# A change to a kernel

A Trainium2 kernel in Tile. Each change is traced through the code before it is run; then its result is given, and at the end why.

## The inputs

From the reference program:

~~~python
D_MODEL = 1024
BATCH = 1
SEQ = 512
DEPTH = 2
N_MIXERS = 4
RMS_EPS = 1e-6
LN_EPS = 1e-5
NEG_INF = -1e30
BIG = 1e9
D_FF = -(-8 * D_MODEL // (3 * 256)) * 256
CONV_WIDTH = 31
NSA_HEAD_DIM = 64
NSA_HEADS = D_MODEL // NSA_HEAD_DIM
NSA_KV_GROUPS = 4
NSA_CMP_BLOCK = 32
NSA_CMP_STRIDE = 16
NSA_SLC_BLOCK = 64
NSA_TOP_N = 16
NSA_LOCAL_BLOCKS = 2
NSA_WINDOW = 512
NSA_Q_CHUNK = 32
NSA_PROJ = NSA_HEADS * NSA_HEAD_DIM + 6 * NSA_KV_GROUPS * NSA_HEAD_DIM + 3 * NSA_HEADS
ROPE_THETA = 500000.0
ROPE_DIMS = NSA_HEAD_DIM // 4
S5_GROUP = 16
S5_STATE = 64
S5_N_GROUPS = D_MODEL // S5_GROUP
POOL_WINDOWS = (2, 4, 8, 16)
POOL_GROUP = D_MODEL // len(POOL_WINDOWS)
kernel_name = 'hybrid_conv_nsa_s5_pool_trunk'
~~~

The reference program's inputs, by name, type and shape:

~~~text
x: float32 [1, 512, 1024]
positions: int32 [512]
norm_mix: float32 [2, 1024]
norm_ffn: float32 [2, 1024]
ffn_w_in: float32 [2, 1024, 5632]
ffn_w_out: float32 [2, 2816, 1024]
conv_w_in: float32 [1, 1024, 2048]
conv_b_in: float32 [1, 2048]
conv_w_dw: float32 [1, 31, 1024]
conv_b_dw: float32 [1, 1024]
conv_ln_g: float32 [1, 1024]
conv_ln_b: float32 [1, 1024]
conv_w_out: float32 [1, 1024, 1024]
nsa_w_in: float32 [1, 1024, 2608]
nsa_q_gain: float32 [1, 64]
nsa_k_gain: float32 [1, 3, 64]
nsa_cmp_pos: float32 [1, 2, 32, 64]
nsa_cmp_w1: float32 [1, 2, 2048, 64]
nsa_cmp_b1: float32 [1, 2, 64]
nsa_cmp_w2: float32 [1, 2, 64, 64]
nsa_w_out: float32 [1, 1024, 1024]
s5_lam_re: float32 [0, 64, 64]
s5_lam_im: float32 [0, 64, 64]
s5_log_step: float32 [0, 64]
s5_b_re: float32 [0, 64, 64, 16]
s5_b_im: float32 [0, 64, 64, 16]
s5_c_re: float32 [0, 64, 16, 64]
s5_c_im: float32 [0, 64, 16, 64]
s5_d: float32 [0, 1024]
s5_w_glu: float32 [0, 1024, 2048]
s5_b_glu: float32 [0, 2048]
pool_w: float32 [0, 4, 256, 256]
pool_scale: float32 [0, 1024]
~~~

## The kernel

This version passes the check below. Parts that the changes do not touch are left out, as marked.

~~~python
import math
from contextlib import ExitStack
import numpy as np
import concourse.bass as bass
import concourse.tile as tile
from concourse import mybir
from concourse._compat import with_exitstack
F32 = mybir.dt.float32
F32R = mybir.dt.float32r
BF16 = mybir.dt.bfloat16
I32 = mybir.dt.int32
AF = mybir.ActivationFunctionType
ALU = mybir.AluOpType
AX = mybir.AxisListType
PSUM = bass.MemoryType.PSUM
P = 128
T = 512
D = 1024
NK = 8
# ... lines 20 to 30 left out
VW = 448
# ... lines 32 to 42 left out
N_MASK = 0
N_VM = 128
N_SEL = N_VM + 256
N_E = N_SEL + 72
NNSA = N_E + 768
DVE_CONV = (0, 1, 4)
POOL_CONV = (2, 3)
PE_CONV = (5, 6, 7)
BAND_BUFS = 3
ACT_BANDS = 3
def _two_pi_pieces():
    rest, out = 2.0 * math.pi, []
    for _ in range(4):
# ... lines 56 to 58 left out
        out.append(piece)
        rest -= piece
    out.append(float(np.float32(rest)))
    return out
# ... lines 63 to 69 stand in the diff
    tp = ctx.enter_context(tc.tile_pool(name="tp", bufs=2))
    hx = [ExitStack()]
    hps = [hx[0].enter_context(tc.tile_pool(name="hp", bufs=1))]
    cnt = [0]
    def nm(s):
        cnt[0] += 1
        return f"{s}_{cnt[0]}"
    units = []
    def add(name, i, cols):
        units.append((A[name][i], cols))
# ... lines 80 to 104 left out
        add("nw_v3", i, 840)
        if i % 2:
            add("nw_v2", i // 2, 560)
# ... lines 108 to 114 stand in the diff
            return
        ap, cols = units[i]
# ... lines 117 to 139 stand in the diff
    nc.sync.dma_start(vec, A["vec"])
    x = [xp.tile([P, T], F32, tag=f"x{m}", name=f"x{m}") for m in range(NK)]
    for m in range(NK):
        nc.sync.dma_start(x[m], A["xT"][m])
        if m < 3:
            w_dma(m)
    wdw = cst.tile([P, NK * TAPS], F32, name="wdw")
    nc.gpsimd.dma_start(wdw, A["wdw"])
    cc = cst.tile([P, NCST], F32, name="cc")
    nc.gpsimd.dma_start(cc, A["cc"])
# ... lines 150 to 158 left out
    def mm3(ps, wh, wl, xh, xl, first, last):
        nc.tensor.matmul(ps, wh, xh, start=first, stop=False)
        nc.tensor.matmul(ps, wh, xl, start=False, stop=False)
        nc.tensor.matmul(ps, wl, xh, start=False, stop=last)
# ... lines 163 to 178 left out
    hh, hl = [None] * NK, [None] * NK
    def split_x(m, gcol):
        hh[m] = hps[0].tile([P, T], F32R, tag=f"hh{m}", name=nm(f"hh{m}"))
        hl[m] = hps[0].tile([P, T], F32R, tag=f"hl{m}", name=nm(f"hl{m}"))
        g = v(gcol + m)
        nc.scalar.activation(hh[m], x[m], AF.Copy, scale=g)
        nc.vector.scalar_tensor_tensor(hl[m], x[m], g, hh[m], ALU.mult, ALU.subtract)
    def sum_x(m, acc, eng=None):
        if m == 0:
            nc.scalar.activation(acc, x[m], AF.Square)
        else:
            sq = tp.tile([P, T], F32, tag="sq", name=nm("sq"))
            nc.scalar.activation(sq, x[m], AF.Square)
            (eng or nc.gpsimd).tensor_tensor(acc, acc, sq, ALU.add)
# ... lines 193 to 198 left out
        ps = pool.tile([P, T], F32, tag=tag, name=nm("ssq"))
# ... lines 200 to 204 left out
    def norm_b(r, pool, tag):
        ps2 = pool.tile([P, T], F32, tag=tag, name=nm("rbc"))
        for t in range(4):
            nc.tensor.matmul(ps2[:, t * P:(t + 1) * P], r[:, t:t + 1].to_broadcast([P, P]), ident,
                             start=True, stop=True)
# ... lines 210 to 234 stand in the diff
        with ExitStack() as cx:
            cp = cx.enter_context(tc.tile_pool(name="cp", bufs=1, side="right"))
            ct = cx.enter_context(tc.tile_pool(name="ct", bufs=2, side="right"))
            px = ExitStack()
            pm = px.enter_context(tc.tile_pool(name="pm", bufs=5, space=PSUM))
            pc = px.enter_context(tc.tile_pool(name="pc", bufs=2, space=PSUM))
            pa = px.enter_context(tc.tile_pool(name="pa", bufs=1, space=PSUM))
            u = [cp.tile([P, 32 + T], F32, tag=f"u{i}", name=f"u{i}") for i in range(NK)]
            for i in range(NK):
                nc.gpsimd.memset(u[i][:, :32], 0.0)
            vch = [t[:, 32:] for t in u]
            vt = [None] * NK
            npe = len(PE_CONV)
            wtab = cp.tile([P, npe, 2, 32], F32, name="wtab")
            nc.gpsimd.dma_start(wtab, A["wtab"])
            i64 = cp.tile([P, 64], F32, name="i64")
            nc.gpsimd.dma_start(i64, A["i64"])
            wth = cp.tile([P, npe, 2, 32], F32R, name="wth")
            wtl = cp.tile([P, npe, 2, 32], F32R, name="wtl")
            band = {}
            def make_band(n, eng):
                j, g = divmod(n, 2)
                b = []
                for s, w in ((0, wth), (1, wtl)):
                    t = cp.tile([P, 32, 64], F32R, tag=f"bd{s}", bufs=BAND_BUFS, name=f"bd{j}{g}{s}")
# ... lines 260 to 264 left out
            pss = [pm.tile([P, T], F32, tag="pm", name=nm("pp")) for _ in range(4)]
# ... lines 266 to 281 left out
                gr = ct.tile([P, T], F32, tag="A", bufs=3, name=f"gr{i}")
# ... lines 283 to 294 left out
            taps = []
            def conv_dve(chs, then):
                cs = {}
                def first(i):
                    def f():
                        cs[i] = pc.tile([P, T], F32, tag="pc", name=f"cv{i}")
                        nc.vector.tensor_scalar(cs[i], u[i][:, 2:2 + T], wtap(i, 0), v(V_BDW + i),
                                                ALU.mult, ALU.add)
                    return f
                def tap(i, j):
                    def f():
                        nc.vector.scalar_tensor_tensor(cs[i], u[i][:, 2 + j:2 + j + T], wtap(i, j), cs[i],
                                                       ALU.mult, ALU.add)
                        if j == TAPS - 1:
                            vt[i] = cs[i]
                            then(i)
                    return f
                taps.extend(first(i) for i in chs)
                taps.extend(tap(i, j) for j in range(1, TAPS) for i in chs)
            def fill(us):
                while us > 0.34 and taps:
                    taps.pop(0)()
                    us -= 0.68
            def conv_pool(i):
                c = cp.tile([P, T], F32, tag=f"cq{i}", name=f"cq{i}")
                nc.gpsimd.tensor_scalar(c, u[i][:, 2:2 + T], wtap(i, 0), v(V_BDW + i), ALU.mult, ALU.add)
                def part(j0, j1):
                    for j in range(j0, j1):
                        t = ct.tile([P, T], F32, tag="ptap", bufs=3, name=nm("ptap"))
                        nc.scalar.activation(t, u[i][:, 2 + j:2 + j + T], AF.Copy, scale=wtap(i, j))
# ... lines 325 to 328 left out
            def conv_pe_load(j, i):
                ups = []
                for g in range(2):
                    f = cp.tile([P, 272], F32, tag=f"uf{g}", bufs=2, name=f"uf{i}{g}")
                    nc.gpsimd.memset(f[:, :16], 0.0)
# ... lines 334 to 346 stand in the diff
                    uh, ul = ups[g]
                    for s in range(16):
                        a = slice(16 - s, 272 - s)
# ... lines 350 to 355 stand in the diff
                ce = ct.tile([P, 2, 256], F32, tag="B", bufs=3, name=f"ce{i}")
                for g in range(2):
                    nc.scalar.activation(ce[:, g, :], ps[:, g, :], AF.Identity, bias=v(V_BDW2 + 2 * i + g))
                c = cp.tile([P, 2, 256], F32, tag=f"c{j}", name=f"c{i}")
                for g in range(2):
                    for par in range(2):
                        nc.sync.dma_start(c[g * 64:g * 64 + 64, par, :], ce[par * 64:par * 64 + 64, g, :])
                vt[i] = c
            sh, st = {}, {}
            def ln_shift(chs):
                ps = pa.tile([P, T], F32, tag="pa", name="shift")
                for n, i in enumerate(chs):
                    nc.tensor.matmul(ps, onesb, vt[i], start=n == 0, stop=n == len(chs) - 1)
                s = ct.tile([P, T], F32, tag="s", name="s", bufs=1)
                nc.scalar.activation(s, ps, AF.Copy, scale=float(D / (128 * len(chs))))
                sh["s"] = s
            def ln_stat(i, first, last):
                if first:
                    st["m"] = pm.tile([P, T], F32, tag="pm", name="lnm")
                    st["q"] = pm.tile([P, T], F32, tag="pm", name="lnq")
                s = sh["s"]
                if i in PE_CONV:
                    nc.vector.tensor_tensor(vch[i].rearrange("p (t two) -> p two t", two=2), vt[i],
                                            s.rearrange("p (t two) -> p two t", two=2), ALU.subtract)
                else:
                    nc.vector.tensor_tensor(vch[i], vt[i], s, ALU.subtract)
                sq = ct.tile([P, T], F32, tag="A", bufs=3, name=f"lsq{i}")
                nc.scalar.activation(sq, vch[i], AF.Square)
                nc.tensor.matmul(st["m"], onesb, vch[i], start=first, stop=last)
                nc.tensor.matmul(st["q"], onesb, sq, start=first, stop=last)
            def keep(i):
                nc.scalar.activation(vch[i], vt[i], AF.Copy)
                vt[i] = vch[i]
            ups, pend = {}, None
            pool_parts = []
            def pool_run(n):
                while n and pool_parts:
                    part, j0 = pool_parts[0]
                    j1 = min(j0 + n, TAPS)
                    part(j0, j1)
                    n -= j1 - j0
                    if j1 == TAPS:
                        pool_parts.pop(0)
                    else:
                        pool_parts[0] = (part, j1)
            def after_glu(i):
                if i in POOL_CONV:
                    pool_parts.append((conv_pool(i), 1))
                if i in PE_CONV:
                    j = PE_CONV.index(i)
                    ups[j] = conv_pe_load(j, i)
                if i == DVE_CONV[1]:
# ... lines 408 to 454 stand in the diff
            mean = ct.tile([P, T], F32, tag="s", name="mean", bufs=1)
            nc.scalar.activation(mean, st["m"], AF.Copy)
# ... lines 457 to 459 left out
            nc.vector.tensor_tensor(var, st["q"], m2, ALU.subtract)
            nc.vector.tensor_scalar(var, var, 0.0, LN_EPS, ALU.max, ALU.add)
            for i in range(2):
                nc.vector.tensor_tensor(vch[i], vch[i], mean, ALU.subtract)
            rs = rsqrt(ct, var, P, T, "lnr")
# ... lines 465 to 485 stand in the diff
                nc.vector.tensor_tensor(x[m], x[m], ps, ALU.add)
                finish_x(m, V_NF0, acc)
# ... lines 488 to 497 stand in the diff
            def norm_2():
                box["R"] = norm_b(box["r"], pa, "pa")
            pss = proj_start(pm, "pm", hh, hl, {5: norm_1, 7: norm_2})
            R = box["R"]
            ah, al = [], []
            def act(f, pG, pU):
                g = ft.tile([P, T], F32, tag="g", name=nm("g"))
                nc.vector.tensor_tensor(g, pG, R, ALU.mult)
                nc.scalar.activation(g, g, AF.Silu)
                y = ft.tile([P, T], F32, tag="y", name=nm("y"))
                nc.vector.tensor_tensor(y, pU, R, ALU.mult)
                nc.vector.tensor_tensor(y, y, g, ALU.mult)
                h_ = fp.tile([P, T], F32R, tag=f"ah{f}", name=nm("ah"))
                l_ = fp.tile([P, T], F32R, tag=f"al{f}", name=nm("al"))
                nc.scalar.activation(h_, y, AF.Copy)
                nc.vector.tensor_tensor(l_, y, h_, ALU.subtract)
                ah.append(h_)
                al.append(l_)
            act(0, pss[0], pss[1])
            act(1, pss[2], pss[3])
            for f in range(2, NF):
                pG = proj_tile(pm, "pm")
                pU = proj_tile(pm, "pm")
                act(f, pG, pU)
            acc = new_acc() if gnext is not None else None
            for m in range(NK):
                ps = pm.tile([P, T], F32, tag="pm", name=nm("fo"))
# ... lines 525 to 536 left out
    def rope_tables():
        cosT = cst.tile([P, T], F32, name="cosT")
        sinT = cst.tile([P, T], F32, name="sinT")
        pos = tp.tile([P, T], I32, tag="sq", name="pos")
        nc.gpsimd.dma_start(pos, A["positions"].partition_broadcast(P))
        pf = tp.tile([P, T], F32, tag="sq", name="posf")
        n = tp.tile([P, T], F32, tag="sq", name="ropen")
# ... lines 544 to 558 left out
        return cosT, sinT
    def nsa(acc, cosT, sinT, gnext):
# ... lines 561 to 567 stand in the diff
        kst, klo, kcb, vcb = {}, {}, [], {}
# ... lines 569 to 585 stand in the diff
            y = rsqrt(C["p"], a, n, T, "qr", eng)
            yh = C["p"].tile([n, T], F32R, tag="qyh", name=nm("qyh"))
            yl = C["p"].tile([n, T], F32R, tag="qyl", name=nm("qyl"))
            nc.scalar.activation(yh, y, AF.Copy)
            nc.vector.tensor_tensor(yl, y, yh, ALU.subtract)
            return yh, yl
        def qk_norm(C, q, c, n, y, dst, pp, tag):
            bc = pp.tile([P, T], F32, tag=tag, name=nm("bc"))
            nc.tensor.matmul(bc, C["er"][:n, c, :], y[0], start=True, stop=False)
            nc.tensor.matmul(bc, C["er"][:n, c, :], y[1], start=False, stop=True)
            if dst is None:
                nc.vector.tensor_tensor(q, q, bc, ALU.mult)
            else:
# ... lines 599 to 609 stand in the diff
                t = kp.tile([P, 16, P], F32, tag="w1", name=f"w1_{c}{hf}", bufs=2)
                nc.gpsimd.memset(t, 0.0)
                for par in range(2):
# ... lines 613 to 658 stand in the diff
            nc.tensor.matmul(ps[:n], C["selr"][:, c, :n], sh_, start=first, stop=False)
            nc.tensor.matmul(ps[:n], C["selr"][:, c, :n], sl_, start=False, stop=last)
            t1 = kp.tile([P, T], F32, tag="t1", name=nm("t1"))
            nc.gpsimd.tensor_tensor(t1, rot, sinT, ALU.mult)
            nc.vector.tensor_tensor(q, q, cosT, ALU.mult)
            nc.vector.tensor_tensor(q, q, t1, ALU.add)
        def k_evac(c, ps):
            q = ap_.tile([P, T], F32, tag=f"kst{c}", name=nm("kraw"))
            nc.vector.tensor_tensor(q, ps, R, ALU.mult)
            ks.append(q)
            if c == 0:
                box["k"] = p2.tile([P, T], F32, tag="p2", name="ksq")
            box["kz", c] = post_1(q, V_KG + c // 2)
        def k_post(c):
            post_2(ks[c], box["kz", c], c, 12, box["k"], c == 0, c == 5)
        def q_evac(j, ps):
            q = op.tile([P, T], F32, tag=f"o{j}", name=nm("qraw"))
            nc.vector.tensor_tensor(q, ps, R, ALU.mult)
            oT.append(q)
            box["qz", j] = post_1(q, V_QG)
        def q_post(j):
            g, jj = divmod(j, 4)
            if jj == 0:
                box["q", g] = p2.tile([P, T], F32, tag="p2", name=nm("psq"))
# ... lines 683 to 706 stand in the diff
            pB = p2.tile([P, 2, 32], F32, tag="p2", name=nm("pB"))
            for q in range(16):
                nc.tensor.matmul(pA, w1[c, 0][:, q, :], kr[c][:, :, q, 0:32], start=q == 0, stop=q == 15)
            for q in range(16):
                nc.tensor.matmul(pB, w1[c, 1][:, q, :], kr[c][:, :, q, 2:34], start=q == 0, stop=q == 15)
            hb = kp.tile([P, 2, 32], F32, name=f"hb{c}")
            nc.vector.tensor_copy(hb, pB)
            hid = kp.tile([P, 2, 32], F32, name=f"hid{c}")
            nc.gpsimd.memset(hid, 0.0)
            cb = kp.tile([P, 1], F32, name=f"cb{c}")
            nc.vector.tensor_tensor(cb, pA[:, 0, 0:1], hb[:, 0, 31:32], ALU.add)
            nc.vector.tensor_tensor(cb, cb, v(V_CB + c), ALU.add)
            hv = hid[:, :, :31]
            nc.vector.scalar_tensor_tensor(hv, pA[:, :, 1:32], cb, hb[:, :, 0:31], ALU.add, ALU.add)
            t = kp.tile([P, 2, 31], F32, name=f"gt{c}")
# ... lines 722 to 727 left out
            box["hid", c] = hid
        def cmp_out(c):
            hid = box["hid", c]
            for a in range(2):
                pk = p2.tile([P, P], F32, tag="p2", name=nm("pk"))
# ... lines 733 to 740 left out
                else:
# ... lines 742 to 744 left out
                    for jj in range(2):
                        vm = kp.tile([P, P], F32, tag="vm", name=nm("vm"))
                        nc.vector.tensor_tensor(vm, pk, C["z"][:, N_VM + jj * 128:N_VM + jj * 128 + 128], ALU.mult)
                        vch_ = ap_.tile([P, P], F32R, name=f"vch{a}{jj}")
                        vcl_ = ap_.tile([P, P], F32R, name=f"vcl{a}{jj}")
                        nc.scalar.activation(vch_, vm, AF.Copy)
                        nc.vector.tensor_tensor(vcl_, vm, vch_, ALU.subtract)
                        vcb[a, jj] = (vch_, vcl_)
        k_evac(0, pss[0])
        k_evac(1, pss[1])
        for a in range(2):
            nc.vector.tensor_tensor(to_cmp(1, a), seq16(pss[2 + a]), seq16(R), ALU.mult)
        for c in range(2, 6):
            ps = proj_tile(px, "px")
# ... lines 759 to 764 left out
        ps = proj_tile(px, "px")
        k_post(5)
        box["ky"] = qk_rs(C, box["k"], 12, nc.vector)
        q_evac(0, ps)
        ps = proj_tile(px, "px")
        q_post(0)
# ... lines 771 to 778 stand in the diff
                    k_norm(c)
# ... lines 780 to 796 stand in the diff
                cmp_mlp(1)
            q_evac(j, ps)
        nrt = ap_.tile([P, 4], F32, name="nrt")
# ... lines 800 to 803 left out
        def v_mm(wn, pst, k0, n):
            wh, wl = wn
            for t in range(4):
                for k in range(k0, k0 + n):
                    c = slice((k - k0) * 280, (k - k0 + 1) * 280)
                    tk = slice(t * P, (t + 1) * P)
                    nc.tensor.matmul(pst[t], hh[k][:, tk], wh[:, c], start=k == 0, stop=False)
                    nc.tensor.matmul(pst[t], hh[k][:, tk], wl[:, c], start=False, stop=False)
                    nc.tensor.matmul(pst[t], hl[k][:, tk], wh[:, c], start=False, stop=k == NK - 1)
        def v_evac(hf, pst):
            br = 1 + hf
            for t in range(4):
# ... lines 816 to 818 left out
                nc.scalar.activation(vview(vh[br], t), src, AF.Copy, scale=r1)
                nc.vector.scalar_tensor_tensor(vview(vl[br], t), src, r1, vview(vh[br], t), ALU.mult, ALU.subtract)
# ... lines 821 to 825 left out
        for hf in range(2):
            psv[hf] = [px.tile([P, 280], F32, tag="px", name=nm("pv")) for _ in range(4)]
# ... lines 828 to 837 left out
            if hf == 0:
# ... lines 839 to 841 left out
                av = pool(cx, "av", 1, side="right", reuse_waits="tile")
                for br in (1, 2):
                    vh[br] = av.tile([P, 4 * VW + 64], F32R, name=f"vh{br}")
                    vl[br] = av.tile([P, 4 * VW + 64], F32R, name=f"vl{br}")
                    vf[br] = av.tile([P, VW + 64], F32, name=f"vf{br}")
                    nc.gpsimd.memset(vh[br].bitcast(F32), 0.0)
                    nc.gpsimd.memset(vl[br].bitcast(F32), 0.0)
                    nc.gpsimd.memset(vf[br], 0.0)
                gates = av.tile([P, 4, 48], F32, name="gates")
            wn = next_w()
# ... lines 852 to 859 left out
        ppx.close()
        sx = ExitStack()
        rw = dict(reuse_waits="tile")
        qp = pool(sx, "qp", 2, side="right", **rw)
        q3 = pool(sx, "q3", 2, **rw)
        pm = pool(sx, "apm", 1, space=PSUM, **rw)
        pS = pool(sx, "apS", 3, space=PSUM, **rw)
        pT = pool(sx, "apT", 3, space=PSUM, **rw)
        pO = pool(sx, "apO", 1, space=PSUM, **rw)
        qst, pcT = {}, {}
# ... lines 870 to 884 stand in the diff
                    qst[j, par] = S
            def scores(jj):
                q = oT[2 * p + jj]
                ps = pm.tile([P, 4, 64], F32, tag="pm", name=nm("psc"))
                for t in range(4):
                    nc.tensor.matmul(ps[:, t, :], q[:, t * P:(t + 1) * P], kcb[a], start=True, stop=True)
# ... lines 891 to 903 stand in the diff
                    .unsqueeze(2).to_broadcast([P, 4, 4, 32]), ALU.mult)
                l = qp.tile([P, 16], F32, tag="cl", name=nm("cl"))
                nc.vector.tensor_reduce(l, s3, AX.X, ALU.add)
                nc.vector.tensor_scalar(l, l, 0.5, None, ALU.max)
                nc.vector.reciprocal(l, l)
                r0 = 2 * (p % 2)
                gv = gates[:, :, 8 * a:8 * a + 8].rearrange("p t (h r) -> p t r h", h=2)[:, :, r0:r0 + 2, :]
                lv = l.rearrange("p (t j h) -> p t j h", t=4, j=2)
                nc.vector.tensor_tensor(lv, lv, gv, ALU.mult)
                nc.vector.tensor_tensor(s3, s3, l.unsqueeze(2).to_broadcast([P, 16, 32]), ALU.mult)
            def trans():
                pt = pm.tile([P, T], F32, tag="pm", name=nm("pct"))
                for t in range(4):
                    nc.tensor.transpose(pt[:, t * P:(t + 1) * P], sc[:, t].rearrange("p j n -> p (j n)"), ident)
                ph = q3.tile([P, T], F32R, tag="pch", name=nm("pch"))
                pl = q3.tile([P, T], F32R, tag="pcl", name=nm("pcl"))
# ... lines 920 to 926 stand in the diff
            U = dict(j=j, par=par, br=br)
            U["P"] = q3.tile([P, 1280], F32, tag="Pm", name=nm("Pm"))
# ... lines 929 to 931 left out
        def scores(U, t):
            j, par, br = U["j"], U["par"], U["br"]
            a, r = divmod(j, 4)
            g = 2 * a + par
            h = 4 * g + r
            stk, ks_, kl = qst[j, par], kst[br, g], klo[br, a]
            lo = slice(par * 64, par * 64 + 64)
            w = P * (t + 1)
            n = max(w, 256)
            tq = slice(t * P, (t + 1) * P)
            mx, sm = U["mx"][:, t:t + 1], U["sm"][:, t:t + 1]
            ps = pS.tile([P, T], F32, tag="S", name=nm("S"))
            nc.tensor.matmul(ps[:, :n], stk[:, tq], ks_[:, :n], start=True, stop=False)
            nc.tensor.matmul(ps[:, :n], stk[lo, tq], kl[lo, :n], start=False, stop=False)
            nc.tensor.matmul(ps[:, t * P:w], idb, mskb, start=False, stop=True)
            nc.vector.tensor_reduce(mx, ps[:, :w], AX.X, ALU.max)
            nc.vector.tensor_scalar(mx, mx, -SCALE, None, ALU.mult)
            Pt = U["P"][:, offs(t):offs(t) + w]
            nc.scalar.activation(Pt, ps[:, :w], AF.Exp, bias=mx, scale=SCALE, accum_out=sm)
            def weigh():
                nc.vector.reciprocal(sm, sm)
                nc.gpsimd.tensor_scalar(Pt, Pt, sm, gates[:, t, br * 16 + h:br * 16 + h + 1], ALU.mult, ALU.mult)
            return weigh
# ... lines 955 to 961 left out
            pt = pT.tile([P, T], F32, tag="T", name=nm("T"))
            for t in range(kc, 4):
                o = offs(t) + P * kc
                nc.tensor.transpose(pt[:, (t - kc) * P:(t - kc + 1) * P], U["P"][:, o:o + P], ident)
# ... lines 966 to 972 left out
        def values(U, kc):
            j, par, br = U["j"], U["par"], U["br"]
            a, r = divmod(j, 4)
            first = par == 0 and br == 1
            last = par == 1 and br == 2
# ... lines 978 to 998 left out
        us = [(j, par, br) for j in range(8) for par in range(2) for br in (1, 2)]
        N = len(us)
        fill_ = []
        U = {}
        for n in range(N + 2):
# ... lines 1004 to 1008 left out
            if S:
                w3 = scores(U[n], 3)
                w2 = scores(U[n], 2)
# ... lines 1012 to 1039 left out
        with ExitStack() as sx:
            po = pool(sx, "apo", 8, space=PSUM, **rw)
# ... lines 1042 to 1044 left out
            for j in range(NK):
                h_ = ohp.tile([P, T], F32R, name=nm("oh"))
                l_ = ohp.tile([P, T], F32R, name=nm("ol"))
# ... lines 1048 to 1052 left out
                ps = proj_tile(po, "po", oh, ol)
# ... lines 1054 to 1079 left out
    for jj in range(2):
        for par in range(2):
# ... lines 1082 to 1084 left out
def _layout(a):
# ... lines 1086 to 1089 left out
    def cols(v):
# ... lines 1091 to 1112 left out
    bd = f["conv_b_dw"][0].reshape(NK, 2, 64)
# ... lines 1114 to 1144 left out
    fs, fi, o8, o6 = [], [], [], []
# ... lines 1146 to 1160 left out
    for hf in range(2):
        z = np.concatenate([kv[1 + hf][1], gt[:, hf * 24:hf * 24 + 24]], 1).reshape(NK, P, 280).transpose(1, 0, 2)
        v3 += [z[:, 0:3].reshape(P, 840), z[:, 3:6].reshape(P, 840)]
        v2.append(z[:, 6:].reshape(P, 560))
# ... lines 1165 to 1171 left out
    o["cw2"] = f["nsa_cmp_w2"][0]
    ps = f["nsa_cmp_pos"][0].transpose(2, 0, 1)
    o["cpos"] = np.concatenate([ps, ps], 0)
    return {k: np.ascontiguousarray(x) for k, x in o.items()}
def kernel(**inputs):
    import concourse.bacc as bacc
    from concourse.bass_utils import run_bass_kernel_spmd
    nc = bacc.Bacc("TRN2", target_bir_lowering=False, num_devices=1)
    arrays = _layout(inputs)
# ... lines 1181 to 1187 stand in the diff
    return np.ascontiguousarray(got.reshape(D, T).T).reshape(1, T, D)
~~~

## The check

Each version is built for the chip and then run in the instruction-level simulator with its race detector on. The run must end, and the outputs must be finite and agree with the reference within bounds. A version can fail by a data race, a semaphore race, a deadlock, NaN or inf, wrong values, a read of memory that it has not written, or a refusal by the build. The simulator fills memory that was never written with NaN and refuses most reads of bytes that still belong to an earlier tile. Tile gives a tile its slot at its first write; tiles of one tag take their slots in the order in which the code first writes them, while other ready work may be reordered; a deadlock over slots is found when the kernel is built. The race detector takes semaphore waits and drains, with what follows from them, as order. Queue order serves between TensorE's matmuls and transposes, except in the row-tile case below; on another engine it does not order a compute instruction's write after an earlier compute instruction's read, whatever the distance. It also counts as data races, when nothing orders them, two engines on one PSUM bank and 32-partition quadrant, reads included; two matmuls from different row tiles of one tiling mode into one bank and quadrant; and two Pool instructions in which different Q7 cores both read or both write the same 16 partitions, the cores being counted from each operand's start partition. A wait on an engine's compute instruction covers its earlier compute instructions. Most reads of SBUF or PSUM bytes last written under another tensor's name are refused, padding included.

## Change 1, to the kernel above

~~~diff
--- before.py
+++ after.py
@@ -63,7 +63,6 @@
 @with_exitstack
 def trunk(ctx: ExitStack, tc: tile.TileContext, A, out):
     nc = tc.nc
-    ctx.enter_context(tc.manual_schedule())
     cst = ctx.enter_context(tc.tile_pool(name="cst", bufs=1))
     xp = ctx.enter_context(tc.tile_pool(name="xp", bufs=1))
     wp = ctx.enter_context(tc.tile_pool(name="wp", bufs=3))
@@ -108,7 +107,7 @@
     for i in range(8):
         add("nw_o", i, 1024)
     add_ffn(1)
-    raws, split = {}, {}
+    raws, split, los = {}, {}, set()
     state = {"next": 0}
     def w_dma(i):
         if i in raws or i >= len(units):
@@ -117,23 +116,30 @@
         t = wp.tile([P, 1024], F32, tag="wr", name=f"wr{i}")
         nc.sync.dma_start(t[:, :cols], ap)
         raws[i] = t
-    def w_split(i):
+    def w_hi(i):
         if i in split or i >= len(units):
             return
         w_dma(i)
         cols = units[i][1]
-        r = raws[i]
         hi = wp.tile([P, 1024], F32R, tag="wh", name=f"wh{i}", bufs=2)
         lo = wp.tile([P, 1024], F32R, tag="wl", name=f"wl{i}", bufs=2)
-        nc.scalar.activation(hi[:, :cols], r[:, :cols], AF.Copy)
-        nc.vector.tensor_tensor(lo[:, :cols], r[:, :cols], hi[:, :cols], ALU.subtract)
+        nc.scalar.activation(hi[:, :cols], raws[i][:, :cols], AF.Copy)
         split[i] = (hi, lo)
-    def next_w(look=1):
+    def w_lo(i=None):
+        i = state["next"] if i is None else i
+        if i in los or i >= len(units):
+            return
+        cols = units[i][1]
+        hi, lo = split[i]
+        nc.vector.tensor_tensor(lo[:, :cols], raws[i][:, :cols], hi[:, :cols], ALU.subtract)
+        los.add(i)
+    def next_w():
         i = state["next"]
+        w_hi(i)
+        w_lo(i)
         state["next"] += 1
-        for k in range(i, i + look + 1):
-            w_split(k)
-        for k in range(i, i + look + 3):
+        w_hi(i + 1)
+        for k in range(i, i + 4):
             w_dma(k)
         return split[i]
     vec = cst.tile([P, NVEC], F32, name="vec")
@@ -210,25 +216,36 @@
         R = tp.tile([P, T], F32, tag="Rb", name=nm("Rb"), bufs=1)
         nc.scalar.activation(R, ps2, AF.Copy)
         return R
-    def proj_start(pool, tag, xh, xl, hooks):
+    def proj_start(pool, tag, xh, xl, hooks=None, pre=None):
+        hooks = hooks or {}
         pss = [pool.tile([P, T], F32, tag=tag, name=nm("pp")) for _ in range(4)]
+        if pre:
+            pre(0)
         for i in range(4):
             wh, wl = next_w()
             for k2 in range(2):
                 k = 2 * i + k2
+                if pre and k + 1 < NK:
+                    pre(k + 1)
                 for m in range(4):
                     c = slice(k2 * T + m * P, k2 * T + (m + 1) * P)
                     mm3(pss[m], wh[:, c], wl[:, c], xh[k], xl[k], k == 0, k == NK - 1)
+                if k2 == 0:
+                    w_lo()
                 if k in hooks:
                     hooks[k]()
         return pss
-    def proj_tile(pool, tag, xh=None, xl=None):
+    def proj_tile(pool, tag, xh=None, xl=None, mid=None):
         xh, xl = xh or hh, xl or hl
         ps = pool.tile([P, T], F32, tag=tag, name=nm("pp"))
         wh, wl = next_w()
         for k in range(NK):
             c = slice(k * P, (k + 1) * P)
             mm3(ps, wh[:, c], wl[:, c], xh[k], xl[k], k == 0, k == NK - 1)
+            if k == 3:
+                w_lo()
+                if mid:
+                    mid()
         return ps
     def conv_module():
         acc = new_acc()
@@ -334,13 +351,18 @@
                     for par in range(2):
                         nc.sync.dma_start(f[par * 64:par * 64 + 64, 16:],
                                           u[i][g * 64:g * 64 + 64, 32 + 256 * par:288 + 256 * par])
+                    ups.append(f)
+                return ups
+            def conv_pe_split(i, fs):
+                ups = []
+                for g, f in enumerate(fs):
                     h_ = cp.tile([P, 272], F32R, tag=f"uh{g}", bufs=2, name=f"uh{i}{g}")
                     l_ = cp.tile([P, 272], F32R, tag=f"ul{g}", bufs=2, name=f"ul{i}{g}")
                     nc.scalar.activation(h_, f, AF.Copy)
                     nc.vector.tensor_tensor(l_, f, h_, ALU.subtract)
                     ups.append((h_, l_))
                 return ups
-            def conv_pe(j, i, ups):
+            def conv_pe(j, i, ups, mid):
                 ps = pa.tile([P, 2, 256], F32, tag="pa", name=f"cpe{i}")
                 for g in range(2):
                     bh, bl = band[j, g]
@@ -350,6 +372,8 @@
                         m = slice(2 * s, 2 * s + 2)
                         mm3(ps[:, g, :], bh[:, m, :].rearrange("p a b -> p (a b)"),
                             bl[:, m, :].rearrange("p a b -> p (a b)"), uh[:, a], ul[:, a], s == 0, s == 15)
+                        if s % 8 == 7:
+                            mid()
                     n = 2 * j + g + BAND_BUFS
                     if n < 2 * npe:
                         make_band(n, nc.vector)
@@ -408,47 +432,47 @@
                     conv_dve(DVE_CONV[:2], keep)
                 if i in DVE_CONV[2:]:
                     conv_dve((i,), lambda i: None)
+            def bg(us):
+                def f():
+                    fill(us)
+                    pool_run(2)
+                return f
             for i in range(2, NK):
-                pA = proj_tile(pm, "pm")
+                bg(0.5)()
+                pA = proj_tile(pm, "pm", mid=bg(1.0))
                 if i == 2:
                     R = norm_b(r, pa, "pa")
                     glu(0, pss[0], pss[1])
                     glu(1, pss[2], pss[3])
                     after_glu(0)
                     after_glu(1)
-                    fill(1.5)
                 else:
                     glu(i - 1, *pend)
                     after_glu(i - 1)
-                    fill(2.0)
-                pool_run(4)
-                pG = proj_tile(pm, "pm")
-                fill(4.0)
-                pool_run(4)
+                    bg(1.3)()
+                pG = proj_tile(pm, "pm", mid=bg(2.0))
+                if i - 1 in PE_CONV:
+                    j = PE_CONV.index(i - 1)
+                    ups[j] = conv_pe_split(i - 1, ups[j])
                 pend = (pA, pG)
                 if i - 2 in PE_CONV:
                     j = PE_CONV.index(i - 2)
-                    conv_pe(j, i - 2, ups[j])
-                    fill(6.0)
-                    pool_run(8)
+                    fill(4.0)
+                    conv_pe(j, i - 2, ups[j], bg(2.0))
             glu(NK - 1, *pend)
             after_glu(NK - 1)
-            fill(2.0)
-            first = True
-            for j in range(npe - 2, npe):
-                if j == npe - 2:
-                    ln_shift(DVE_CONV[:2])
-                    ln_stat(DVE_CONV[0], True, False)
-                    ln_stat(DVE_CONV[1], False, False)
-                    ln_stat(PE_CONV[0], False, False)
-                conv_pe(j, PE_CONV[j], ups[j])
-                fill(8.0)
-                pool_run(8)
-            for i in POOL_CONV:
-                pool_run(100)
+            bg(3.0)()
+            conv_pe(npe - 2, PE_CONV[-2], ups[npe - 2], bg(3.0))
+            ups[npe - 1] = conv_pe_split(PE_CONV[-1], ups[npe - 1])
+            conv_pe(npe - 1, PE_CONV[-1], ups[npe - 1], bg(3.0))
+            while len(taps) > 8 or pool_parts:
+                bg(4.0)()
+            ln_shift(DVE_CONV[:2])
+            ln_stat(DVE_CONV[0], True, False)
+            ln_stat(DVE_CONV[1], False, False)
+            for i in PE_CONV + POOL_CONV:
+                fill(1.0)
                 ln_stat(i, False, False)
-            for j in range(npe - 2, npe):
-                ln_stat(PE_CONV[j], False, False)
             fill(1000)
             for n, i in enumerate(DVE_CONV[2:]):
                 ln_stat(i, False, n == len(DVE_CONV) - 3)
@@ -465,21 +489,22 @@
             px.close()
             po = cx.enter_context(tc.tile_pool(name="po", bufs=6, space=PSUM, reuse_waits="tile"))
             ah, al = [], []
-            for i in range(NK):
+            def ln_out(i):
                 if i > 1:
                     nc.vector.tensor_tensor(vch[i], vch[i], mean, ALU.subtract)
                 nc.vector.tensor_tensor(vch[i], vch[i], rs, ALU.mult)
                 y = ct.tile([P, T], F32, tag="A", bufs=3, name=f"lny{i}")
                 nc.scalar.activation(y, vch[i], AF.Silu, scale=v(V_LNG + i), bias=v(V_LNB + i))
                 if i % 4 == 0:
-                    ah4, al4 = (cp.tile([P, 4, T], F32R, tag=f"bd{s}", bufs=BAND_BUFS, name=f"a{s}{i}")
-                                for s in range(2))
-                h_, l_ = ah4[:, i % 4, :], al4[:, i % 4, :]
+                    box["a4"] = [cp.tile([P, 4, T], F32R, tag=f"bd{s}", bufs=BAND_BUFS, name=f"a{s}{i}")
+                                 for s in range(2)]
+                h_, l_ = (z[:, i % 4, :] for z in box["a4"])
                 nc.scalar.activation(h_, y, AF.Copy)
                 nc.vector.tensor_tensor(l_, y, h_, ALU.subtract)
                 ah.append(h_)
                 al.append(l_)
-            pss = proj_start(po, "po", ah, al, {})
+            box = {}
+            pss = proj_start(po, "po", ah, al, pre=ln_out)
             acc = new_acc()
             for m in range(NK):
                 ps = pss[m] if m < 4 else proj_tile(po, "po", ah, al)
@@ -488,10 +513,10 @@
         return acc
     def ffn(acc, gnext):
         with ExitStack() as cx:
-            fp = cx.enter_context(tc.tile_pool(name="fp", bufs=1, side="right"))
-            ft = cx.enter_context(tc.tile_pool(name="ft", bufs=2, side="right"))
-            pm = cx.enter_context(tc.tile_pool(name="fpm", bufs=6, space=PSUM))
-            pa = cx.enter_context(tc.tile_pool(name="fpa", bufs=2, space=PSUM))
+            fp = cx.enter_context(tc.tile_pool(name="fp", bufs=1, side="right", reuse_waits="tile"))
+            ft = cx.enter_context(tc.tile_pool(name="ft", bufs=2, side="right", reuse_waits="tile"))
+            pm = cx.enter_context(tc.tile_pool(name="fpm", bufs=6, space=PSUM, reuse_waits="tile"))
+            pa = cx.enter_context(tc.tile_pool(name="fpa", bufs=2, space=PSUM, reuse_waits="tile"))
             box = {}
             def norm_1():
                 box["r"] = norm_a(acc, pa, "pa")
@@ -561,7 +586,7 @@
         cx = ExitStack()
         def pool(cxx, name, bufs, **kw):
             return cxx.enter_context(tc.tile_pool(name=name, bufs=bufs, **kw))
-        ap_ = pool(cx, "ap", 1, side="right")
+        ap_ = pool(cx, "ap", 1, side="right", reuse_waits="tile")
         idb = ap_.tile([P, P], BF16, name="idb")
         nc.scalar.activation(idb, ident, AF.Copy)
         mskb = ap_.tile([P, P], BF16, name="mskb")
@@ -569,17 +594,18 @@
         rot_n = [0]
         def consts(p, n, nc_):
             z = p.tile([P, NNSA], F32, name=nm("cn"))
-            nc.gpsimd.dma_start(z, A["cn"])
+            nc.sync.dma_start(z, A["cn"])
             selr = p.tile([P, 6, 12], F32R, name=nm("selr"))
-            nc.scalar.activation(selr, z[:, N_SEL:N_SEL + 72].rearrange("p (a b) -> p a b", a=6), AF.Copy)
             er = p.tile([n, nc_, P], F32R, name=nm("er"))
-            nc.scalar.activation(er, z[:n, N_E:N_E + nc_ * P].rearrange("p (a b) -> p a b", a=nc_), AF.Copy)
+            def split_c():
+                nc.scalar.activation(selr, z[:, N_SEL:N_SEL + 72].rearrange("p (a b) -> p a b", a=6), AF.Copy)
+                nc.scalar.activation(er, z[:n, N_E:N_E + nc_ * P].rearrange("p (a b) -> p a b", a=nc_), AF.Copy)
             rots = []
             for i in range(2):
                 r_ = p.tile([P, T], F32, name=nm("rot"))
                 nc.gpsimd.memset(r_, 0.0)
                 rots.append(r_)
-            return dict(z=z, selr=selr, er=er, rots=rots, p=p)
+            return dict(z=z, selr=selr, er=er, rots=rots, p=p, split=split_c)
         def qk_rs(C, ps, n, eng):
             a = C["p"].tile([n, T], F32, tag="qa", name=nm("qa"))
             nc.vector.tensor_scalar(a, ps[:n], RMS_EPS, None, ALU.add)
@@ -599,11 +625,11 @@
                 d, s = dst
                 nc.vector.tensor_tensor(d, s(q), s(bc), ALU.mult)
         ppx = ExitStack()
-        px = pool(ppx, "apx", 4, space=PSUM)
-        p2 = pool(ppx, "ap2", 4, space=PSUM)
-        op = pool(cx, "op", 1, side="right")
+        px = pool(ppx, "apx", 4, space=PSUM, reuse_waits="tile")
+        p2 = pool(ppx, "ap2", 4, space=PSUM, reuse_waits="tile")
+        op = pool(cx, "op", 1, side="right", reuse_waits="tile")
         sx = ExitStack()
-        kp = pool(sx, "kp", 1, side="right")
+        kp = pool(sx, "kp", 1, side="right", reuse_waits="tile")
         w1 = {}
         def load_w1(c):
             for hf in range(2):
@@ -613,46 +639,45 @@
                     nc.gpsimd.dma_start(t[par * 64:par * 64 + 64, :, par * 64:par * 64 + 64],
                                         A["cw1"][c][:, 16 * hf:16 * hf + 16])
                 w1[c, hf] = t
-        load_w1(0)
-        kr = []
-        for c in range(2):
-            t = kp.tile([P, 2, 16, 34], F32, name=f"kr{c}")
-            for a in range(2):
-                nc.gpsimd.dma_start(t[:, a, :, 0], A["cpos"][:, c, :16])
-                nc.gpsimd.dma_start(t[:, a, :, 33], A["cpos"][:, c, 16:])
-            kr.append(t)
+        kr = [kp.tile([P, 2, 16, 34], F32, name=f"kr{c}") for c in range(2)]
         C = consts(kp, 12, 6)
-        nc.scalar.activation(mskb, C["z"][:, N_MASK:N_MASK + 128], AF.Copy)
         w2 = kp.tile([P, 2, P], F32, name="w2")
-        nc.gpsimd.memset(w2, 0.0)
-        for c in range(2):
-            for par in range(2):
-                nc.gpsimd.dma_start(w2[par * 64:par * 64 + 64, c, par * 64:par * 64 + 64], A["cw2"][c])
+        def loads():
+            nc.scalar.activation(mskb, C["z"][:, N_MASK:N_MASK + 128], AF.Copy)
+            for c in range(2):
+                for a in range(2):
+                    nc.gpsimd.dma_start(kr[c][:, a, :, 0], A["cpos"][:, c, :16])
+                    nc.gpsimd.dma_start(kr[c][:, a, :, 33], A["cpos"][:, c, 16:])
+            load_w1(0)
+            nc.gpsimd.memset(w2, 0.0)
+            for c in range(2):
+                for par in range(2):
+                    nc.gpsimd.dma_start(w2[par * 64:par * 64 + 64, c, par * 64:par * 64 + 64], A["cw2"][c])
         ks, oT = [], []
         box = {}
         def norm_1():
             box["r"] = norm_a(acc, p2, "p2")
         def norm_2():
             box["R"] = norm_b(box["r"], p2, "p2")
-        pss = proj_start(px, "px", hh, hl, {5: norm_1, 7: norm_2})
+        pss = proj_start(px, "px", hh, hl, {2: loads, 3: C["split"], 5: norm_1, 7: norm_2})
         rt, R = box["r"], box["R"]
         def to_cmp(c, a):
             return kr[c][:, a, :, 1:33].rearrange("p q n -> p n q")
         def seq16(t):
             return t.rearrange("p (n q) -> p n q", q=16)
         def post_1(q, gc):
+            sh_ = kp.tile([P, T], F32R, tag="qsh", name=nm("qsh"), bufs=2)
+            sl_ = kp.tile([P, T], F32R, tag="qsl", name=nm("qsl"), bufs=2)
             sq = kp.tile([P, T], F32, tag="qsq", name=nm("qsq"))
             nc.scalar.activation(sq, q, AF.Square)
-            sh_ = kp.tile([P, T], F32R, tag="qsh", name=nm("qsh"), bufs=2)
-            sl_ = kp.tile([P, T], F32R, tag="qsl", name=nm("qsl"), bufs=2)
             nc.scalar.activation(sh_, sq, AF.Copy)
+            nc.vector.tensor_tensor(sl_, sq, sh_, ALU.subtract)
             nc.scalar.activation(q, q, AF.Copy, scale=v(gc))
             rot = C["rots"][rot_n[0] % 2]
             rot_n[0] += 1
             for b in (0, 64):
                 nc.sync.dma_start(rot[b:b + 8], q[b + 8:b + 16])
                 nc.sync.dma_start(rot[b + 8:b + 16], q[b:b + 8])
-            nc.vector.tensor_tensor(sl_, sq, sh_, ALU.subtract)
             return sh_, sl_, rot
         def post_2(q, z, c, n, ps, first, last):
             sh_, sl_, rot = z
@@ -683,24 +708,26 @@
             post_2(oT[j], box["qz", j], jj, 8, box["q", g], jj == 0, jj == 3)
         def q_norm(j):
             qk_norm(C, oT[j], j % 4, 8, box["qy", j // 4], None, p2, "p2")
-        def k_stack(c):
-            br, a = divmod(c, 2)
-            k = ks[c]
-            kl = ap_.tile([P, T], F32R, name=f"kl{br}{a}")
-            klo[br, a] = kl
+        def k_move(c):
             k2s = []
             for par in range(2):
                 hs = slice(par * 64, par * 64 + 64)
                 k2 = kp.tile([P, T], F32, tag="k2", name=nm("k2"), bufs=2)
                 for half in range(2):
-                    nc.sync.dma_start(k2[half * 64:half * 64 + 64], k[hs])
+                    nc.sync.dma_start(k2[half * 64:half * 64 + 64], ks[c][hs])
                 k2s.append(k2)
+            box["k2", c] = k2s
+        def k_stack(c):
+            br, a = divmod(c, 2)
+            kl = ap_.tile([P, T], F32R, name=f"kl{br}{a}")
+            klo[br, a] = kl
             for par in range(2):
+                k2 = box["k2", c][par]
                 hs = slice(par * 64, par * 64 + 64)
                 tag = f"kst{c}" if par else f"ks{br}{a}"
                 t = ap_.tile([P, T], F32R, tag=tag, name=nm("kst"))
-                nc.scalar.activation(t, k2s[par], AF.Copy)
-                nc.vector.tensor_tensor(kl[hs], k2s[par][hs], t[hs], ALU.subtract)
+                nc.scalar.activation(t, k2, AF.Copy)
+                nc.vector.tensor_tensor(kl[hs], k2[hs], t[hs], ALU.subtract)
                 kst[br, 2 * a + par] = t
         def cmp_mlp(c):
             pA = p2.tile([P, 2, 32], F32, tag="p2", name=nm("pA"))
@@ -771,8 +798,24 @@
         q_evac(1, ps)
         def k_norm(c):
             qk_norm(C, ks[c], c, 12, box["ky"], None if c > 1 else (to_cmp(0, c), seq16), p2, "p2")
+        def mids(j):
+            def f():
+                if j == 3:
+                    k_move(2)
+                elif j == 4:
+                    k_stack(2)
+                    k_move(3)
+                elif j == 5:
+                    k_stack(3)
+                    k_move(4)
+                elif j == 6:
+                    k_stack(4)
+                    k_move(5)
+                elif j == 7:
+                    k_stack(5)
+            return f
         for j in range(2, NK):
-            ps = proj_tile(px, "px")
+            ps = proj_tile(px, "px", mid=mids(j))
             q_post(j - 1)
             if j == 2:
                 for c in range(3):
@@ -780,17 +823,12 @@
             elif j == 3:
                 for c in range(3, 6):
                     k_norm(c)
-                k_stack(2)
             elif j == 4:
                 box["qy", 0] = qk_rs(C, box["q", 0], 8, nc.gpsimd)
                 cmp_mlp(0)
-                k_stack(3)
             elif j == 5:
                 load_w1(1)
                 cmp_out(0)
-                k_stack(4)
-            elif j == 6:
-                k_stack(5)
             elif j == 7:
                 q_norm(0)
                 q_norm(1)
@@ -870,15 +908,20 @@
         def q_pair(p):
             a = p // 2
             sc = qp.tile([P, 4, 2, 64], F32, tag="sc", name=nm("sc"), bufs=1)
-            def stacks(jj):
-                j = 2 * p + jj
-                q = oT[j]
+            def move(jj):
+                q = oT[2 * p + jj]
+                box["q2", jj] = []
                 for par in range(2):
                     hs = slice(par * 64, par * 64 + 64)
-                    ls = slice(64 - par * 64, 128 - par * 64)
                     q2 = qp.tile([P, T], F32, tag="q2", name=nm("q2"))
                     for half in range(2):
                         nc.sync.dma_start(q2[half * 64:half * 64 + 64], q[hs])
+                    box["q2", jj].append(q2)
+            def stacks(jj):
+                j = 2 * p + jj
+                for par in range(2):
+                    ls = slice(64 - par * 64, 128 - par * 64)
+                    q2 = box["q2", jj][par]
                     S = qp.tile([P, T], F32R, tag=f"S{par}", name=nm("St"), bufs=3)
                     nc.scalar.activation(S, q2, AF.Copy)
                     nc.vector.tensor_tensor(S[ls], q2[ls], S[ls], ALU.subtract)
@@ -891,13 +934,15 @@
                 nc.vector.scalar_tensor_tensor(
                     sc[:, :, jj, :], ps, SCALE,
                     cc[:, C_CADD:C_CADD + 256].rearrange("p (t n) -> p t n", t=4), ALU.mult, ALU.add)
-            def soft():
+            def soft_a():
                 s3 = sc.rearrange("p t j (h n) -> p (t j h) n", h=2)
                 m = qp.tile([P, 16], F32, tag="cm", name=nm("cm"))
                 nc.vector.tensor_reduce(m, s3, AX.X, ALU.max)
                 nc.vector.tensor_tensor(s3, s3, m.unsqueeze(2).to_broadcast([P, 16, 32]), ALU.subtract)
                 sf = sc.rearrange("p t j n -> p (t j n)")
                 nc.scalar.activation(sf, sf, AF.Exp)
+            def soft_b():
+                s3 = sc.rearrange("p t j (h n) -> p (t j h) n", h=2)
                 s5 = sc.rearrange("p t j (h n) -> p t (j h) n", h=2)
                 nc.vector.tensor_tensor(
                     s5, s5, cc[:, C_CMUL:C_CMUL + 128].rearrange("p (t n) -> p t n", t=4)
@@ -920,7 +965,8 @@
                 nc.scalar.activation(ph, pt, AF.Copy)
                 nc.vector.tensor_tensor(pl, pt, ph, ALU.subtract)
                 pcT[p] = (ph, pl)
-            return [lambda: stacks(0), lambda: scores(0), lambda: scores(1), soft, trans, lambda: stacks(1)]
+            return [lambda: (move(0), scores(0)), lambda: (stacks(0), scores(1)), lambda: (move(1), soft_a()),
+                    lambda: (stacks(1), soft_b()), trans]
         def offs(t):
             return P * t * (t + 1) // 2
         def begin(j, par, br):
@@ -1181,7 +1227,7 @@
     aps = {k: nc.dram_tensor(k, a.shape, mybir.dt.from_np(a.dtype), kind="ExternalInput").ap()
            for k, a in arrays.items()}
     out = nc.dram_tensor("outT", (NK, P, T), F32, kind="ExternalOutput").ap()
-    with tile.TileContext(nc) as tc:
+    with tile.TileContext(nc, schedule_with_timeline_sim=True) as tc:
         trunk(tc, aps, out)
     r = run_bass_kernel_spmd(nc, [arrays], core_ids=[0])
     got = np.asarray(r.results[0]["outT"])
~~~

### Trace

1. The diff, in order.
- `tc.manual_schedule()` goes.
- `w_split` becomes `w_hi` and `w_lo` (tags `wr` 3, `wh` 2, `wl` 2).
- `next_w` loses `look`; `proj_start` gains `pre`, `proj_tile` gains `mid`.
- `conv_pe_load` is cut, with `conv_pe_split` new (`uf`, `uh`, `ul`, 2 each); `conv_pe` calls `mid`.
- The conv loop and LayerNorm statistics are re-paced (`pm` 5, `pa` 1, `pc` 2).
- `ln_out` is called through `pre` (tag `bd{s}`).
- FFN and NSA pools gain `reuse_waits="tile"`.
- NSA constants move to the sync queue and to hooks.
- `post_1` is reordered; `k_stack` is split into `k_move` and `k_stack` (`k2`, 2).
- `q_pair` is split into five items (`q2` 2, `S` 3).
- `schedule_with_timeline_sim=True` is added.

2. Weight stream. Can a slot be asked for before its last reader is issued? `w_dma(0..2)` fill the three `wr` slots. `next_w(0)` issues hi0, lo0, hi1, then `w_dma(3)`, which takes wr0; its readers hi0 and lo0 are already issued. At a middle trip i, hi(i+1) takes the `wh` slot of i-1, read by matmuls that in `proj_start` and `proj_tile` were issued earlier. `w_lo()` sees `state["next"]` = i+1, and `split[i+1]` exists because `next_w` called `w_hi(i+1)`. Its slot is that of lo(i-1). At the last unit both return on `i >= len(units)`. In loops without `w_lo`, the next `next_w` calls `w_lo(i)` before returning, so no lo is read unwritten.

3. `proj_start` with `pre`. Does the matmul at k find `ah[k]`? `pre(0)` runs first, then `pre(k + 1)` before the matmuls of k, up to `k + 1 < NK`. So `ah` has two entries at k=0 and eight at k=7. `ah` is passed as the same list object. `box["a4"]` is set at i=0 and 4, each [P,4,T], 2048 elements, as [P,32,64] has. Two tiles fit the three `bd` slots, and the band matmuls are all issued. `box = {}` precedes the call, so the closure is bound.

4. PE convolution. Loads occur at `after_glu(5)` (trip i=6), `after_glu(6)` (i=7) and `after_glu(7)` (after the loop). Trip 6 splits channel 5, and trip 7 splits 6 and then runs `conv_pe(0, 5)`. The third `uf` load takes the slot of channel 5, already split. After the loop, `conv_pe(1, 6)` runs on split tiles, then `conv_pe_split(7)` takes the `uh`/`ul` slots of channel 5, whose matmuls are issued. Each `ups[j]` is a list of pairs before `conv_pe` unpacks it.

5. `conv_pe` puts two accumulation groups, g=0 and g=1, into columns 0-255 and 256-511 of one bank. The Trainium skill's PSUM page says a first matmul clears the written bits of the whole bank in the quadrants written, so an interleaved g=1 start would spoil g=0. In code order the 16 trips of g=0 end before the g=1 start, and `mid` adds no matmul: `fill` issues VectorE taps with ScalarE copies, and the printed lines of `pool_run` are elementwise. With manual scheduling gone the scheduler may reorder ready work. Both groups' operands are written before the first matmul, g=0 first. This stays a residual risk rather than a finding.

6. Does the conv tail terminate, and does it see complete taps? Channels 0 and 1 give 62 taps, then channel 4 gives 31. `while len(taps) > 8 or pool_parts` leaves at most 8, all of channel 4, so `keep` has set `vt[0]` and `vt[1]`. `pool_run(2)` pops each part at `TAPS`, so the loop ends. `first(4)` takes a `pc` slot freed by a `keep` issued earlier. `ln_shift` takes the single `pa` after both convolutions were evacuated. `lnm` and `lnq` take two of five `pm` slots. After `fill(1000)` no tap of channel 4 is left before its `ln_stat`, which is the last and carries stop. `mean` takes tag `s` after the last subtraction of the shift.

7. NSA constants. Hook 2 reads `C["z"]` into `mskb`, after the sync DMA in `consts`. Hook 3 fills `selr` and `er`; the first `selr` use is in `post_2`, after `proj_start` returns. `kr` columns 0 and 33 are written by `loads`, columns 1 to 32 by `to_cmp`, and `cmp_mlp` follows both. `w2` is zeroed before its diagonal DMAs. These DMAs touch SBUF and DRAM only.

8. `post_1` computes `sl_` from `sq` and `sh_` before `q` is scaled in place; `sq` was already taken, so the value is unchanged. The `qsh` and `qsl` tiles are still written in code order.

9. `k_move` and `k_stack`. `k_norm(2)` is issued after the j=2 projection, before `k_move(2)` in the middle of j=3; `k_norm(3..5)` at the end of j=3 precedes `k_move(3)` at j=4. Each later mid calls `k_stack(c)` before `k_move(c+1)`, so the two `k2` slots have had their readers issued. `k_stack(5)` comes at j=7. The tile tagged `kst{c}` replaces the raw key, whose DMA readers are in `k_move(c)`, earlier.

10. `q_pair`. `move(0)` fills both `q2` slots, `stacks(0)` reads them, then `move(1)` refills and `stacks(1)` reads. `soft_b` defines `s3` again, and `m` stays in `soft_a`. `scores` reads `oT` directly. `trans` is still fifth, so `pcT` is no later in item count; `stacks(1)` moves from sixth to fourth. `stacks(0)` moves from first to second. The lines that pop the items are left out. An early `S` write for j=2p+3 would wait for readers of j=2p, which do not depend on it, so no cycle appears.

11. Pools and scheduler. `reuse_waits="tile"` is already used on `po` and `av` in passing code; no tile grows. Tile generates the semaphores and tracks access, so removing the manual order leaves read-after-write and reuse edges in place. The steps above give a program order in which each traced slot request follows its readers, and same-tag writes keep that order.

12. Forecast: no traced line fails. The riskiest new access is the deferred `lo` write under a free scheduler, closed by `w_lo(i)` in `next_w` and by its two-slot order. What remains open is scheduler behaviour around the shared-bank groups and the unseen fill loop. The version should pass.

Verdict before the run: it passes the check (chance of passing: 68 in 100).

### Result

The version passed the check.

## Why change 1 passed

A near version deadlocked:

~~~text
DeadlockException: Deadlock detected!
Tile qsq_331_4517 (needed by I-4518, InstActivation from kernel.py::671) is waiting for a slot of tag 'qsq' of pool 'kp' (bufs=1); all of that tag's slots are held by qsq_327_4505.
If the tiles on a line above must be live at the same time, raise bufs= for their tag or give some of them another tag.
  line 1231, in kernel: with tile.TileContext(nc) as tc:
~~~

From that version to this one:

~~~diff
--- before.py
+++ after.py
@@ -64,5 +64,4 @@
 def trunk(ctx: ExitStack, tc: tile.TileContext, A, out):
     nc = tc.nc
-    ctx.enter_context(tc.manual_schedule())
     cst = ctx.enter_context(tc.tile_pool(name="cst", bufs=1))
     xp = ctx.enter_context(tc.tile_pool(name="xp", bufs=1))
@@ -668,9 +667,10 @@
             return t.rearrange("p (n q) -> p n q", q=16)
         def post_1(q, gc):
+            sh_ = kp.tile([P, T], F32R, tag="qsh", name=nm("qsh"), bufs=2)
+            sl_ = kp.tile([P, T], F32R, tag="qsl", name=nm("qsl"), bufs=2)
             sq = kp.tile([P, T], F32, tag="qsq", name=nm("qsq"))
             nc.scalar.activation(sq, q, AF.Square)
-            sh_ = kp.tile([P, T], F32R, tag="qsh", name=nm("qsh"), bufs=2)
-            sl_ = kp.tile([P, T], F32R, tag="qsl", name=nm("qsl"), bufs=2)
             nc.scalar.activation(sh_, sq, AF.Copy)
+            nc.vector.tensor_tensor(sl_, sq, sh_, ALU.subtract)
             nc.scalar.activation(q, q, AF.Copy, scale=v(gc))
             rot = C["rots"][rot_n[0] % 2]
@@ -679,8 +679,7 @@
                 nc.sync.dma_start(rot[b:b + 8], q[b + 8:b + 16])
                 nc.sync.dma_start(rot[b + 8:b + 16], q[b:b + 8])
-            return sq, sh_, sl_, rot
+            return sh_, sl_, rot
         def post_2(q, z, c, n, ps, first, last):
-            sq, sh_, sl_, rot = z
-            nc.vector.tensor_tensor(sl_, sq, sh_, ALU.subtract)
+            sh_, sl_, rot = z
             nc.tensor.matmul(ps[:n], C["selr"][:, c, :n], sh_, start=first, stop=False)
             nc.tensor.matmul(ps[:n], C["selr"][:, c, :n], sl_, start=False, stop=last)
@@ -1229,5 +1228,5 @@
            for k, a in arrays.items()}
     out = nc.dram_tensor("outT", (NK, P, T), F32, kind="ExternalOutput").ap()
-    with tile.TileContext(nc) as tc:
+    with tile.TileContext(nc, schedule_with_timeline_sim=True) as tc:
         trunk(tc, aps, out)
     r = run_bass_kernel_spmd(nc, [arrays], core_ids=[0])
~~~

The tight place is tag `qsq` of pool `kp`, which has one slot, because `k_evac(0, pss[0])` and `k_evac(1, pss[1])` stand back to back and each calls `post_1`. The second `sq` can get its slot only when every reader of the first has been issued. In the passing version those readers, `nc.scalar.activation(sh_, sq, AF.Copy)` and `nc.vector.tensor_tensor(sl_, sq, sh_, ALU.subtract)`, both stand inside `post_1`, so nothing that stands after the next call is needed to release the slot.

In the near version the subtraction stood in `post_2`, which `k_post` calls, and no `k_post` call stands between `k_evac(0, pss[0])` and `k_evac(1, pss[1])`. The message fits: qsq_331 waits while qsq_327 holds the slot, and the three counter names between them are accounted for by qsh, qsl and the next kraw, which leaves no room for a `t1` of a `post_2`. The instruction it names is an activation from line 671, which by the hunk header is `nc.scalar.activation(sq, q, AF.Square)`, here in the second call.

The near version also kept `manual_schedule()`; whether the free scheduler alone would have issued the subtraction in time was not run. The kernel before change 1 kept the subtraction at the end of `post_1`, which protected it under manual order too. The rule that a slot is granted at first write and in code order within a tag comes from the section on the check; the message confirms the one-slot case.

The trace in hindsight. The forecast was right. Step 8 came nearest: it covers the reordering inside `post_1` and says the `qsh` and `qsl` tiles "are still written in code order", but never counts the single `qsq` slot over the two adjacent `k_evac` calls. Step 11 then rests on "each traced slot request", and `qsq` was not among those traced. Step 5 left the order of the two groups of `conv_pe` open, and step 10 left the popping of the `q_pair` items open. The pass settles, for this build and simulator run, that neither caused a failure; it says nothing of the chip.

To carry over. When a reader of a one-slot tile is moved to another function under `manual_schedule()`, list two successive calls in code order and check that the last reader of the first tile still stands before the first write of the second, or at least does not wait for work written behind that write.
